# A change to a kernel

A Trainium2 kernel in Tile for eight cores. Each change is traced through the code before it is run; then its result is given, and at the end why.

## The inputs

From the reference program:

~~~python
D_MODEL = 1024
BATCH = 1
SEQ = 512
DEPTH = 1
DEC_BATCH = 1
DEC_SEQ = 1024
PAST_LEN = 128
MIX_DIM = D_MODEL
POOL_WINDOWS = (2, 4, 8, 16)
N_POOL_GROUPS = len(POOL_WINDOWS)
POOL_DIM = MIX_DIM // 2
POOL_GROUP_DIM = POOL_DIM // N_POOL_GROUPS
N_HEADS = 8
QK_NOPE_DIM = 64
QK_ROPE_DIM = 32
V_HEAD_DIM = 64
ATTN_DIM = N_HEADS * V_HEAD_DIM
Q_LORA_RANK = 384
KV_LORA_RANK = 256
ROPE_THETA = 10000.0
Q_BLOCK = 128
IN_PROJ_DIM = POOL_DIM + Q_LORA_RANK + KV_LORA_RANK + QK_ROPE_DIM
N_EXPERTS = 16
CAPACITY_FACTOR = 2
FFN_HIDDEN = 512
LN_EPS = 1e-5
RMS_EPS = 1e-6
DEEPNORM_ALPHA = (2.0 * DEPTH) ** 0.25
DEEPNORM_BETA = (8.0 * DEPTH) ** -0.25
kernel_name = "hybrid_pool_mla_expert_choice_encoder"
_drawn_inputs = setup_float32
def setup_float32(seed: int = 0) -> dict:
    key = jax.random.key(0)
    ks = jax.random.split(key, 24)
    f32 = jnp.float32
    L = DEPTH
    def nrm(k, shape, scale):
        return jax.random.normal(k, shape, f32) * scale
    return {
        "x_prompt": jax.random.normal(ks[0], (BATCH, SEQ, D_MODEL), f32),
        "x_sample": jax.random.normal(ks[1], (DEC_BATCH, DEC_SEQ, D_MODEL), f32),
        "ln_in_g": 1.0 + nrm(ks[2], (D_MODEL,), 0.02),
        "ln_in_b": nrm(ks[3], (D_MODEL,), 0.02),
        "w_in": nrm(ks[4], (L, D_MODEL, IN_PROJ_DIM), D_MODEL ** -0.5),
        "w_pool": nrm(ks[5], (L, N_POOL_GROUPS, POOL_GROUP_DIM, POOL_GROUP_DIM), POOL_GROUP_DIM ** -0.5),
        "pool_scale": 1.0 + nrm(ks[6], (L, POOL_DIM), 0.1),
        "q_norm_g": 1.0 + nrm(ks[7], (L, Q_LORA_RANK), 0.02),
        "w_uq": nrm(ks[8], (L, Q_LORA_RANK, N_HEADS * (QK_NOPE_DIM + QK_ROPE_DIM)), Q_LORA_RANK ** -0.5),
        "kv_norm_g": 1.0 + nrm(ks[9], (L, KV_LORA_RANK), 0.02),
        "w_ukv": nrm(ks[10], (L, KV_LORA_RANK, N_HEADS * (QK_NOPE_DIM + V_HEAD_DIM)), KV_LORA_RANK ** -0.5),
        "w_o": nrm(ks[11], (L, MIX_DIM, D_MODEL), MIX_DIM ** -0.5 * DEEPNORM_BETA),
        "ln1_g": 1.0 + nrm(ks[12], (L, D_MODEL), 0.02),
        "ln1_b": nrm(ks[13], (L, D_MODEL), 0.02),
        "w_router": nrm(ks[14], (L, D_MODEL, N_EXPERTS), D_MODEL ** -0.5),
        "w_gate": nrm(ks[15], (L, N_EXPERTS, D_MODEL, FFN_HIDDEN), D_MODEL ** -0.5),
        "w_up": nrm(ks[16], (L, N_EXPERTS, D_MODEL, FFN_HIDDEN), D_MODEL ** -0.5),
        "w_down": nrm(ks[17], (L, N_EXPERTS, FFN_HIDDEN, D_MODEL), FFN_HIDDEN ** -0.5 * DEEPNORM_BETA),
        "ln2_g": 1.0 + nrm(ks[18], (L, D_MODEL), 0.02),
        "ln2_b": nrm(ks[19], (L, D_MODEL), 0.02),
    }
def setup_float32(seed=0):
    import zlib
    import numpy as np
    out = dict(_drawn_inputs(seed))
    spreads = {}
    factors = {'ln_in_b': 2.879,
     'q_norm_g': 8.0,
     'kv_norm_g': 8.0,
     'ln2_g': 24.351,
     'ln2_b': 23.88,
     'pool_scale': 4.472,
     'ln1_g': 2.677,
     'ln1_b': 3.73}
    for name, (base, spread) in spreads.items():
        noise = np.random.default_rng([zlib.crc32(name.encode()), seed]).standard_normal(out[name].shape)
        drawn = base * np.exp(spread * noise) if base else spread * noise
        out[name] = __import__('jax').numpy.asarray(drawn.astype(out[name].dtype))
    for name, factor in factors.items():
        out[name] = (out[name] * factor).astype(out[name].dtype)
    return out
def setup_inputs():
    return {k: jnp.asarray(v).astype(jnp.bfloat16) for k, v in setup_float32(0).items()}
~~~

## The kernel

This version passes the check below. Parts that the changes do not touch are left out, as marked.

~~~python
import contextlib
import numpy as np
import concourse.bass as bass
from concourse import mybir
from concourse.libnrt import PhysicalAddress, get_dma_mask_from_physical, logical_to_physical_core_id
F32 = mybir.dt.float32
F16 = mybir.dt.float16
BF = mybir.dt.bfloat16
ALU = mybir.AluOpType
AF = mybir.ActivationFunctionType
AX = mybir.AxisListType
ALPHA = 2.0 ** 0.25
GROUPS = [list(range(8))]
CORE = ("core_a", "core_b", "hbm")
def input_shard_spec():
    return {
        "w_gate": (None, CORE, None, None),
        "w_up": (None, CORE, None, None),
        "w_down": (None, CORE, None, None),
    }
def _tables():
    inv = 1.0 / (10000.0 ** (np.arange(0, 32, 2, dtype=np.float64) / 32))
    rope = np.zeros((8, 128, 2, 192), np.float32)
    aux = np.ones((8, 4 * 192 + 222), np.float32)
    for p in range(8):
# ... lines 26 to 28 left out
        rope[p, :, 0] = np.tile(np.cos(ang), (8, 1))
        rope[p, :, 1] = np.tile(np.sin(ang), (8, 1))
# ... lines 31 to 42 left out
    return rope, aux, keyidx
def on_act(nt, e, i):
    return nt == 4 or e == 1
def route(arm, logical):
    r = logical % 8
    src, root = (PhysicalAddress.from_phys(logical_to_physical_core_id(c, arm.node_id_4), node_id=arm.node_id_4)
                 for c in (logical, logical - r))
    return r, root, get_dma_mask_from_physical(src.phys, root.phys)
def kernel(tc, ins, outs):
    nc = tc.nc
    pid = nc.sync.partition_id()
# ... lines 54 to 72 left out
    x1d = {"s": nc.dram_tensor("x1d_s", (8, 128, 1024), F16, kind="Internal"),
           "p": nc.dram_tensor("x1d_p", (8, 64, 1024), F16, kind="Internal")}
# ... lines 75 to 78 left out
    with contextlib.ExitStack() as ctx:
        W = ctx.enter_context(tc.sbuf_pool(name="W", bufs=1))
        A = ctx.enter_context(tc.sbuf_pool(name="A", bufs=1))
        T = ctx.enter_context(tc.sbuf_pool(name="T", bufs=2))
        cEA, cE1, cE2, cL, cG, cTP = (contextlib.ExitStack() for _ in range(6))
        EA = cEA.enter_context(tc.sbuf_pool(name="EA", bufs=1))
# ... lines 85 to 87 left out
        psum = {}
        def banks(nm, nbig, nsmall):
            cps.close()
            kw = {"reuse_waits": "tile"} if psum else {}
            psum["s"] = cps.enter_context(tc.psum_pool(name="PS" + nm, bufs=nsmall, **kw))
            if nbig:
                psum["b"] = cps.enter_context(tc.psum_pool(name="PB" + nm, bufs=nbig, **kw))
        def big(nm="big"):
            return psum["b"].tile([128, 1024], F32, tag="big", name=nm)
        def small(nm="small", dt=F32, n=512):
            return psum["s"].tile([128, n], dt, tag="small", name=nm)
        banks("0", 0, 8)
        xs, xp = ins["x_sample"], ins["x_prompt"]
        xA = E1.tile([128, 1024], BF, name="xA")
        xB = E1.tile([94, 1024], BF, name="xB")
        w_in = E1.tile([128, 8, 1184], BF, name="w_in_t")
        wv = ins["w_in"][0].rearrange("(k p) f -> p k f", p=128)
        def percol(nm, k, eng):
            h = ins[nm]
            src = h[:] if len(h.shape) == 1 else h[0, :]
            t = W.tile([128, k], BF, name=nm + "_c")
            eng.dma_start(out=t[:], in_=src.rearrange("(r p) -> p r", p=128))
            return t
        def f32(t, k, nm):
            f = W.tile([128, k], F32, name=nm)
            nc.gpsimd.tensor_copy(out=f[:], in_=t[:])
            return f
        ident = W.tile([128, 128], F16, name="ident")
# ... lines 116 to 125 left out
        w_ukv = E1.tile([128, 2, 1024], BF, name="w_ukv_t")
        nc.sync.dma_start(out=w_ukv[:], in_=ins["w_ukv"][0].rearrange("(k p) f -> p k f", p=128))
        rope = E1.tile([128, 2, 192], F32, name="rope")
        nc.sync.dma_start(out=rope[:], in_=rope_d[bass.ds(pid, 1)].rearrange("o p c t -> (o p) c t"))
        nc.sync.dma_start(out=w_in[:, :, 512:896], in_=wv[:, :, 512:896])
        w_uq = E1.tile([128, 3, 768], BF, name="w_uq_t")
        nc.sync.dma_start(out=w_uq[:], in_=ins["w_uq"][0].rearrange("(k p) f -> p k f", p=128))
        nc.sync.dma_start(out=w_in[:, :, 0:512], in_=wv[:, :, 0:512])
        aux = EA.tile([128, 990], F32, name="aux")
        nc.sync.dma_start(out=aux[:], in_=aux_d[bass.ds(pid, 1), :].to_broadcast([128, 990]))
        kidx = W.tile([128, 2], mybir.dt.int32, name="kidx")
        nc.sync.dma_start(out=kidx[:], in_=key_d[bass.ds(pid, 1)].rearrange("o p c -> (o p) c"))
        w_pool = EA.tile([128, 4, 128], BF, name="w_pool_t")
        nc.sync.dma_start(out=w_pool[:], in_=ins["w_pool"][0].rearrange("g c d -> c g d"))
        misct = W.tile([128, 176], F32, name="misct")
        nc.sync.dma_start(out=misct[:], in_=misc_d[:, :])
        sel = W.tile([6, 2, 128], F32, name="sel")
# ... lines 143 to 145 left out
        w_r = W.tile([128, 8, 16], BF, name="w_r_t")
        nc.sync.dma_start(out=w_r[:], in_=ins["w_router"][0].rearrange("(k p) f -> p k f", p=128))
        def bcast(nm, after):
            t = W.tile([128, 1024], BF, name=nm + "_t")
            nc.gpsimd.tensor_copy(out=t[0:1, 0:1], in_=after)
            h = ins[nm]
            src = h[:] if len(h.shape) == 1 else h[0, :]
            nc.sync.dma_start(out=t[:], in_=src.unsqueeze(0).to_broadcast([128, 1024]))
            return t
        tokc = W.tile([128, 8], F16, name="tokc")
        nc.sync.dma_start(out=tokc[:], in_=tok_d[:, :])
        w_o = W.tile([128, 8, 1024], BF, name="w_o_t")
        w_g = W.tile([128, 2, 8, 512], BF, name="w_g_t")
        w_u = W.tile([128, 2, 8, 512], BF, name="w_u_t")
        w_d = W.tile([128, 2, 4, 1024], BF, name="w_d_t")
        iota = misct[:, 0:128]
        onesq = W.tile([128, 128], BF, name="onesq")
        nc.vector.memset(onesq[:], 1.0)
        halves = W.tile([128, 2], BF, name="halves")
        nc.vector.memset(halves[:, 0:1], -1.0)
        nc.vector.memset(halves[:, 1:2], -0.5)
        zer = W.tile([128, 16], F16, name="zer")
        nc.vector.memset(zer[:], 0.0)
        mhalf = W.tile([128, 1], F32, name="mhalf")
        nc.vector.memset(mhalf[:], -0.5)
        warm = W.tile([128, 1], F32, name="warm")
        eps6 = W.tile([128, 1], F32, name="eps6")
        nc.vector.memset(eps6[:], 1e-6)
        eps96 = W.tile([128, 1], F32, name="eps96")
        nc.vector.memset(eps96[:], 96e-6)
        nc.scalar.activation(out=warm[:], in_=eps6[:], func=AF.Sqrt)
        def chunk(src, n, i):
            return src[i][:n] if isinstance(src, list) else src[:n, i * 512:(i + 1) * 512]
        def stats(src, n, eps=1e-5):
            st = T.tile([128, 2, 6], F32, tag="st", name="st")
            for i in range(2):
                nc.vector.bn_stats(out=st[:n, i], in_=chunk(src, n, i))
            mv = T.tile([128, 2], F32, tag="mv", name="mv")
            nc.vector.bn_aggr(out=mv[:n], in_=st[:n].rearrange("p a b -> p (a b)"))
            rs = T.tile([128, 2], F32, tag="rs", name="rs")
            nc.vector.tensor_scalar(out=rs[:n, 0:1], in0=mv[:n, 1:2], scalar1=eps, scalar2=None, op0=ALU.add)
            nc.gpsimd.tensor_tensor(out=rs[:n, 0:1], in0=rs[:n, 0:1], in1=mhalf[:n], op=ALU.pow)
            nc.vector.scalar_tensor_tensor(out=rs[:n, 1:2], in0=mv[:n, 0:1], scalar=-1.0, in1=rs[:n, 0:1],
                                           op0=ALU.mult, op1=ALU.mult)
            return rs
        def normalize(dst, src, rs, n):
            nc.scalar.activation(out=dst[:n, 0:512], in_=chunk(src, n, 0), func=AF.Identity,
                                 scale=rs[:n, 0:1], bias=rs[:n, 1:2])
            nc.vector.tensor_scalar(out=dst[:n, 512:1024], in0=chunk(src, n, 1), scalar1=rs[:n, 0:1],
                                    scalar2=rs[:n, 1:2], op0=ALU.mult, op1=ALU.add)
        def affine(i, dst, src, g, b):
            if i % 2:
                nc.vector.tensor_scalar(out=dst, in0=src, scalar1=g, scalar2=b, op0=ALU.mult, op1=ALU.add)
            else:
                nc.scalar.activation(out=dst, in_=src, func=AF.Identity, scale=g, bias=b)
        xnA = E1.tile([128, 1024], F16, name="xnA")
        xnB = E1.tile([128, 1024], F16, name="xnB")
# ... lines 203 to 207 left out
        xT = A.tile([128, 8, 222], F16, name="xT")
        for (src, n, o) in ((xnA, 128, 0), (xnB, 94, 128)):
# ... lines 210 to 217 left out
        N = 207
        def latent(col, n, gf, nm, post, eps):
            lat = E1.tile([128, n, N], F16, name=nm)
            ps = [small("lat") for _ in range(n)]
            sq = T.tile([128, 3, N], BF, tag="sq", name="sq")
# ... lines 223 to 231 left out
            rs = T.tile([128, N], F32, tag="rsl", name="rsl")
# ... lines 233 to 238 left out
        q_src = EA.tile([128, 6, 192], F16, name="q_src")
        k_src = EA.tile([128, 6, 192], F16, name="k_src")
        v_src = EA.tile([128, 4, 192], F16, name="v_src")
        def evac(dst, p, i):
            for d, s in ((dst[:, 0:128], p[:, 0:128]), (dst[:, 128:192], p[:, 143:207])):
                if i % 2:
                    nc.vector.tensor_copy(out=d, in_=s)
                else:
                    nc.scalar.copy(out=d, in_=s)
        def rope_pair(dst, p1, p2):
            ca, sa = rope[:, 0], rope[:, 1]
            for (o, a, b_, op) in ((dst[:, 4], p1, p2, ALU.subtract), (dst[:, 5], p2, p1, ALU.add)):
                t1 = T.tile([128, 192], F32, tag="r1", name="r1")
                t2 = T.tile([128, 192], F32, tag="r2", name="r2")
                for (t, p, tb) in ((t1, a, ca), (t2, b_, sa)):
                    nc.vector.tensor_tensor(out=t[:, 0:128], in0=p[:, 0:128], in1=tb[:, 0:128], op=ALU.mult)
                    nc.vector.tensor_tensor(out=t[:, 128:192], in0=p[:, 143:207], in1=tb[:, 128:192], op=ALU.mult)
                nc.gpsimd.tensor_tensor(out=o, in0=t1[:], in1=t2[:], op=op)
        wr2 = E1.tile([128, 8, 2, 128], BF, name="wr2")
        wk2 = E1.tile([128, 2, 8, 128], BF, name="wk2")
        wq2 = E1.tile([128, 3, 6, 128], BF, name="wq2")
# ... lines 260 to 284 left out
        qT = EA.tile([97, 8, 192], F16, name="qT")
        kT = EA.tile([97, 8, 192], F16, name="kT")
        vT = EA.tile([64, 8, 192], F16, name="vT")
        nc.gpsimd.memset(kT[96:97], 1.0)
        def xchg(pairs, stream, **kw):
            with tc.collective(replica_groups=GROUPS, shared_outs=[d for d, _ in pairs], sems=len(pairs),
                               stream=stream) as cc:
                incs = [cc.remote_dma_broadcast_einops(d, s, remote_sem=sem, **kw)
                        for (d, s), sem in zip(pairs, cc.sems)]
                for (d, s), sem, inc in zip(pairs, cc.sems, incs):
                    cc.wait_inc(sem, inc, acquire=[d])
        A2A = "R (S i) m t -> S (m i) R t"
        xchg([(kT[0:96], k_src[:]), (vT[:], v_src[:])], "kv", rearrange=A2A)
# ... lines 298 to 310 left out
        for g in range(4):
# ... lines 312 to 315 left out
            u = EA.tile([128, 222], F32, name="u%d" % g)
# ... lines 317 to 320 left out
        nc.sync.dma_start(out=w_o[:], in_=ins["w_o"][0].rearrange("(k p) f -> p k f", p=128))
        def load_expert(t, nm, e, after):
            nc.gpsimd.tensor_copy(out=t[0:1, e, 0, 0:1], in_=after)
            nc.sync.dma_start(out=t[:, e], in_=ins[nm][0, e].rearrange("(k p) f -> p k f", p=128))
# ... lines 325 to 327 left out
        g1, b1, g2, b2 = (bcast(x, us[1][0:1, 0:1]) for x in ("ln1_g", "ln1_b", "ln2_g", "ln2_b"))
        iotaw = W.tile([128, 1024], F16, name="iotaw")
        nc.gpsimd.tensor_copy(out=iotaw[0:1, 0:1], in_=us[1][0:1, 0:1])
        nc.sync.dma_start(out=iotaw[:], in_=iota_d[:, :].to_broadcast([128, 1024]))
        cE1.close()
        E2 = cE2.enter_context(tc.sbuf_pool(name="E2", bufs=1, reuse_waits="tile"))
        class Seq:
            pass
        banks("1", 3, 2)
        seqs = {}
        def prepare(nm, n):
# ... lines 339 to 342 left out
            else:
                cp = [E2.tile([r, 512], F16, name=x) for (x, r) in (("qp", 97), ("kp", 97), ("vp", 64))]
# ... lines 345 to 348 left out
            z.vA = E2.tile([128, z.nq, 65], F16, name="vA" + nm)
            nc.vector.memset(z.vA[:, :, 64:65], 1.0)
            z.mz = E2.tile([128, z.nq, 97], F16, name="mz" + nm)
            nc.gpsimd.memset(z.mz[:], 0.0)
            z.pT = E2.tile([128, z.nq, z.L], F16, name="pT" + nm)
# ... lines 354 to 357 left out
        prepare("s", 128)
        def row_max(z, i):
            p = big("s")
            for c in range(z.L // 512):
                nc.tensor.matmul(p[:, c * 512:(c + 1) * 512], lhsT=z.q[0:96, i],
                                 rhs=z.k[0:96, c * 4:(c + 1) * 4, :], start=True, stop=True)
            nc.vector.tensor_reduce(out=z.mz[:, i, 96:97], in_=p[:, 0:z.L], axis=AX.X, op=ALU.max, negate=True)
            pr = small("mr")
            nc.tensor.matmul(pr[0:97, 0:128], lhsT=z.mz[:, i], rhs=ident[:], start=True, stop=True)
            nc.scalar.copy(out=z.q[96:97, i], in_=pr[96:97, 0:128])
        def probs(z, h, i):
            p = big("st")
            for c in range(2):
                nc.tensor.matmul(p[:, c * 512:(c + 1) * 512], lhsT=z.k[0:97, 2 * i + c],
                                 rhs=z.q[0:97, h * 4:(h + 1) * 4, :], start=True, stop=True)
            nc.scalar.activation(out=z.pT[:, 2 * i:2 * i + 2, h * 512:(h + 1) * 512],
                                 in_=p[:].rearrange("p (c t) -> p c t", c=2), func=AF.Exp)
        def values(nm, lo, hi):
            z = seqs[nm]
            n = z.n
            for s in range(lo, hi):
                for i in range(z.nq):
                    nc.tensor.matmul(z.po[0:n, s * 128:s * 128 + 65], lhsT=z.pT[:, i, s * n:(s + 1) * n],
                                     rhs=z.vA[:, i], start=i == 0, stop=i == z.nq - 1)
            po3 = z.po[0:n].rearrange("p (s d) -> p s d", s=8)
            nc.vector.reciprocal(out=z.rec[:, lo:hi], in_=po3[:, lo:hi, 64])
            nc.vector.tensor_tensor(out=z.o_src[:, lo:hi], in0=po3[:, lo:hi, 0:64],
                                    in1=z.rec[:, lo:hi].unsqueeze(2).to_broadcast([n, hi - lo, 64]), op=ALU.mult)
        pscf = W.tile([128, 4], F32, name="pscf")
        nc.gpsimd.tensor_scalar(out=pscf[:], in0=psc_[:], scalar1=1 / ALPHA, scalar2=1.0, op0=ALU.mult, op1=ALU.mult)
        def pool_project(g):
            p2 = small("pl")
            nc.tensor.matmul(p2[:, 0:192], lhsT=w_pool[:, g], rhs=dbs[g][:], start=True, stop=True)
            nc.scalar.activation(out=mixT[:, g], in_=p2[:, 0:192], func=AF.Copy, scale=pscf[:, g:g + 1])
        S = seqs["s"]
# ... lines 393 to 398 left out
        P = seqs["p"]
        for nm, z in seqs.items():
            z.o_src = E2.tile([z.n, 8, 64], F16, name="o_src" + nm)
            z.rec = E2.tile([z.n, 8], F32, name="rec" + nm)
            z.o_all = A.tile([z.n, 8, 64], F16, name="o_all" + nm)
        mixT = A.tile([128, 4, 192], F16, name="mixT")
        dbs = []
        for g in range(4):
            cur = us[g]
            lo, hi = 1, 222
            for s in range(g + 1):
                nx = EA.tile([128, 222], F32, tag="s%d" % s, name="s%d" % s)
# ... lines 411 to 418 left out
            d = EA.tile([128, 192], F32, tag="d", name="d")
            db = EA.tile([128, 192], F16, name="db%d" % g)
# ... lines 421 to 430 left out
        wrg = W.tile([128, 8, 16], F16, name="wrg")
        wrb = W.tile([128, 8, 16], F16, name="wrb")
# ... lines 433 to 437 left out
        ones16 = W.tile([128, 128], F16, name="ones16")
        nc.vector.memset(ones16[:], 1.0)
        identb = W.tile([128, 128], BF, name="identb")
        nc.vector.tensor_copy(out=identb[:], in_=ident[:])
        sel16 = W.tile([6, 2, 128], BF, name="sel16")
# ... lines 443 to 445 left out
        S.po = big("po")
# ... lines 447 to 450 left out
        OA = "R t S d -> S t R d"
# ... lines 452 to 459 left out
        L = cL.enter_context(tc.sbuf_pool(name="L", bufs=1, reuse_waits="tile"))
        banks("2", 0, 8)
        for (nm, off) in (("s", 0), ("p", 128)):
            z = seqs[nm]
            n = z.n
            z.aT = A.tile([128, 4, n], F16, name="aT" + nm)
            z.pm = pm = [small("mix"), small("mix")]
            for j in range(4):
                for c in range(2):
                    nc.tensor.matmul(pm[c][0:n], lhsT=mixT[:, j, off:off + n], rhs=w_o[:, j, c * 512:(c + 1) * 512],
                                     start=j == 0, stop=False)
            xo = 0 if nm == "s" else 143
            for k in range(8):
                nc.tensor.matmul(pm[k // 4][0:n, k % 4 * 128:(k % 4 + 1) * 128], lhsT=xT[:, k, xo:xo + n], rhs=ident[:],
                                 start=False, stop=False)
            p = small("at", F16, 1024)
            of = z.o_all[:].rearrange("t r d -> t (r d)")
            for j in range(4):
                nc.tensor.transpose(p[:, j * 128:j * 128 + n], of[:, j * 128:(j + 1) * 128], ident[0:n, 0:n])
            nc.vector.tensor_scalar(out=z.aT[:], in0=p[:, 0:512].rearrange("p (j t) -> p j t", j=4)[:, :, 0:n],
                                    scalar1=1 / ALPHA, scalar2=None, op0=ALU.mult)
            for c in range(2):
                cs = slice(c * 512, (c + 1) * 512)
                for j in range(4):
                    nc.tensor.matmul(pm[c][0:n], lhsT=z.aT[:, j], rhs=w_o[:, 4 + j, cs], start=False, stop=j == 3)
        for (nm, off) in (("s", 0), ("p", 128)):
            z = seqs[nm]
            n = z.n
            pm = z.pm
            z.x1 = A.tile([n, 1024], F16, name="x1" + nm)
            normalize(z.x1, pm, stats(pm, n, 1e-5 / ALPHA ** 2), n)
        for (nm, off) in (("s", 0), ("p", 128)):
            z = seqs[nm]
            n = z.n
            x1T = A.tile([128, 8, n], F16, name="x1T" + nm)
            ps = [small("x1t", F16, 1024) for _ in range(2)]
            for k in range(8):
                nc.tensor.transpose(ps[k // 4][:, k % 4 * 128:k % 4 * 128 + n], z.x1[:, k * 128:(k + 1) * 128],
                                    ident[0:n, 0:n])
            p3 = [p[:, 0:512].rearrange("p (k t) -> p k t", k=4)[:, :, 0:n] for p in ps]
            nc.scalar.copy(out=x1T[:, 0:4], in_=p3[0])
            nc.vector.tensor_copy(out=x1T[:, 4:8], in_=p3[1])
            z.pl = pl = small("lg")
            for k in range(8):
                nc.tensor.matmul(pl[0:n, 0:16], lhsT=ones16[:, 0:n], rhs=wrb[:, k], start=k == 0, stop=False)
            for k in range(8):
                nc.tensor.matmul(pl[0:n, 0:16], lhsT=x1T[:, k], rhs=wrg[:, k], start=False, stop=k == 7)
        for (nm, off) in (("s", 0), ("p", 128)):
# ... lines 508 to 510 left out
            nmx = T.tile([128, 1], F32, tag="nmx", name="nmx")
            nc.vector.tensor_reduce(out=nmx[:n], in_=pl[0:n, 0:16], axis=AX.X, op=ALU.max, negate=True)
            ex = T.tile([128, 16], F32, tag="ex", name="ex")
            sm = T.tile([128, 1], F32, tag="sm", name="sm")
            nc.scalar.activation(out=ex[:n], in_=pl[0:n, 0:16], func=AF.Exp, bias=nmx[:n], accum_out=sm[:n])
            od = T.tile([128, 16], F32, tag="od", name="od")
# ... lines 517 to 525 left out
            parts = T.tile([128, 3, 16], BF, tag="parts", name="parts")
            rem = od
            for c in range(3):
                nc.vector.tensor_copy(out=parts[:n, c], in_=rem[:n])
                if c < 2:
                    nr = T.tile([128, 16], F32, tag="rem%d" % c, name="rem%d" % c)
                    nc.vector.tensor_tensor(out=nr[:n], in0=rem[:n], in1=parts[:n, c], op=ALU.subtract)
                    rem = nr
            asrc = A.tile([16, 3, n], BF, name="asrc" + nm)
            p = small("ap", BF, 1024)
            for c in range(3):
                nc.tensor.transpose(p[0:16, c * 128:c * 128 + n], parts[:n, c], identb[0:n, 0:n])
            nc.vector.tensor_copy(out=asrc[:], in_=p[0:16, 0:384].rearrange("p (c t) -> p c t", c=3)[:, :, 0:n])
            z.rows = A.tile([6, 8, n], BF, name="rows" + nm)
            xchg([(z.rows[:], asrc[:])], "a" + nm, rearrange="R (S e) c t -> S (e c) R t")
        for nm in ("s", "p"):
            xchg([(x1d[nm][:, :, :], seqs[nm].x1[:])], "a" + nm, repeat="R p f -> S R p f")
        banks("3", 2, 4)
        G = cG.enter_context(tc.sbuf_pool(name="G", bufs=1, reuse_waits="tile"))
        GC = cG.enter_context(tc.sbuf_pool(name="GC", bufs=4, reuse_waits="tile"))
        GR = G
        xe = L.tile([128, 8, 384], F16, name="xe")
        def gate_of(dst, hi, lo):
            nc.vector.tensor_scalar(out=dst, in0=hi, scalar1=lo, scalar2=1 / ALPHA, op0=ALU.add, op1=ALU.mult)
        for (nm, off, mo) in (("s", 0, 128), ("p", 128, 160)):
            z = seqs[nm]
            n = z.n
            rf = z.rows[:].rearrange("p r t -> p (r t)")
            LEN, nt = z.L, z.nq
            cols = G.tile([128, nt, 2], F32, name="cols" + nm)
            ncols = G.tile([128, nt, 2], F32, name="ncols" + nm)
            gate = G.tile([128, nt, 2], F32, name="gate" + nm)
# ... lines 558 to 566 left out
        for (nm, off, mo) in (("s", 0, 128), ("p", 128, 160)):
# ... lines 568 to 573 left out
            cnt = z.cnt = G.tile([128, nt, 2], F32, name="cnt" + nm)
# ... lines 575 to 581 left out
            for i in range(nt):
                for e in range(2):
                    a = i * 128
                    C = GC.tile([128, 1024], BF, tag="C", name="C")
# ... lines 586 to 596 left out
        for (nm, off, mo) in (("s", 0, 128), ("p", 128, 160)):
# ... lines 598 to 600 left out
            rank = G.tile([128, nt, 2], F32, name="rank" + nm)
# ... lines 602 to 609 left out
            val = G.tile([128, nt, 5], F16, name="val" + nm)
# ... lines 611 to 615 left out
            S_ = G.tile([128, nt, 2, cap], F16, name="S" + nm)
# ... lines 617 to 621 left out
            if nm == "s":
                for e in range(2):
                    for j in range(nt):
                        nc.tensor.matmul(pv[:, e * 8:e * 8 + 5], lhsT=S_[:, j, e], rhs=val[:, j],
                                         start=j == 0, stop=j == nt - 1)
            else:
                for j in range(nt):
                    nc.tensor.matmul(pv[:, 0:5], lhsT=S_[:, j].rearrange("p e s -> p (e s)"), rhs=val[:, j],
                                     start=j == 0, stop=j == nt - 1)
            ne = 2 if nm == "s" else 1
            pvs = G.tile([128, ne, 8], F32, name="pvs" + nm)
            nc.vector.tensor_copy(out=pvs[:, :, 0:5], in_=pv[:, 0:ne * 8].rearrange("p (e c) -> p e c", c=8)[:, :, 0:5])
            idx = G.tile([128, ne], mybir.dt.uint32, name="idx" + nm)
            nc.vector.tensor_copy(out=idx[:], in_=pvs[:, :, 0])
            z.rows_x = []
            for e in range(ne):
                r = GR.tile([128, 1024], F16, name="gx%s%d" % (nm, e))
                nc.gpsimd.indirect_dma_start(r[:], None, x1d[nm][:, :, :].rearrange("r p f -> (r p) f"),
                                             bass.IndirectOffsetOnAxis(ap=idx[:, e:e + 1], axis=0))
                z.rows_x.append(r)
            z.gt = L.tile([128, ne], F32, name="gt" + nm)
            if nm == "s":
                for e in range(2):
                    gate_of(z.gt[:, e:e + 1], pvs[:, e, 1 + 2 * e:2 + 2 * e], pvs[:, e, 2 + 2 * e:3 + 2 * e])
            else:
                for e in range(2):
                    r = slice(e * 64, e * 64 + 64)
                    gate_of(z.gt[r], pvs[r, 0, 1 + 2 * e:2 + 2 * e], pvs[r, 0, 2 + 2 * e:3 + 2 * e])
            z.st = L.tile([128, ne, LEN], F16, name="st" + nm)
            z.pvs = pvs
        for nm in ("s", "p"):
            z = seqs[nm]
            if nm == "s":
                for h in range(4):
                    p = small("xe", F16, 1024)
                    for k in range(2):
                        for e in range(2):
                            o = (k * 2 + e) * 128
                            nc.tensor.transpose(p[:, o:o + 128], z.rows_x[e][:, (h * 2 + k) * 128:(h * 2 + k + 1) * 128],
                                                ident[:])
                    for k in range(2):
                        kk = h * 2 + k
# ... lines 664 to 666 left out
            else:
                for h in range(4):
                    p = small("xe", F16, 1024)
                    for k in range(2):
                        kk = h * 2 + k
                        nc.tensor.transpose(p[:, k * 128:(k + 1) * 128], z.rows_x[0][:, kk * 128:(kk + 1) * 128],
                                            ident[:])
                    for k in range(2):
                        kk = h * 2 + k
                        affine(h, xe[:, kk, 128:256], p[:, k * 128:(k + 1) * 128], g1c[:, kk:kk + 1],
                               b1c[:, kk:kk + 1])
        for nm in ("s", "p"):
            z = seqs[nm]
            for e in range(2 if nm == "s" else 1):
                nc.vector.tensor_scalar(out=z.st[:, e], in0=iotaw[:, 0:z.L], scalar1=z.pvs[:, e, 0:1], scalar2=None,
                                        op0=ALU.is_equal)
        for nm in ("s", "p"):
            z = seqs[nm]
            n = z.n
            z.ax1 = L.tile([n, 1024], F16, name="ax1" + nm)
            for c in range(2):
                cs = slice(c * 512, (c + 1) * 512)
                nc.gpsimd.tensor_copy(out=z.ax1[0:1, c * 512:c * 512 + 1], in_=seqs["p"].gt[0:1, 0:1])
                nc.gpsimd.tensor_tensor(out=z.ax1[:, cs], in0=z.x1[:, cs], in1=g1[:n, cs], op=ALU.mult)
                nc.gpsimd.tensor_tensor(out=z.ax1[:, cs], in0=z.ax1[:, cs], in1=b1[:n, cs], op=ALU.add)
        cG.close()
        ys = L.tile([128, 2, 1024], BF, name="ys")
        yp = L.tile([128, 1024], BF, name="yp")
        hTs = []
        for e in range(2):
            hT = L.tile([128, 4, 192], BF, name="hT%d" % e)
            for f in range(4):
                pg, pu = small("pg"), small("pu")
                for (p, w) in ((pg, w_g), (pu, w_u)):
                    for k in range(8):
                        nc.tensor.matmul(p[:, 0:192], lhsT=w[:, e, k, f * 128:(f + 1) * 128], rhs=xe[:, k, e * 192:(e + 1) * 192],
                                         start=k == 0, stop=k == 7)
                sg = T.tile([128, 192], F32, tag="sg", name="sg")
                nc.scalar.activation(out=sg[:], in_=pg[:, 0:192], func=AF.Silu)
                nc.vector.tensor_tensor(out=hT[:, f], in0=sg[:], in1=pu[:, 0:192], op=ALU.mult)
            hTs.append(hT)
        for e in range(2):
            pd = [small("pd"), small("pd")]
            for c in range(2):
                for f in range(4):
                    nc.tensor.matmul(pd[c][:], lhsT=hTs[e][:, f, e * 64:e * 64 + 128],
                                     rhs=w_d[:, e, f, c * 512:(c + 1) * 512], start=f == 0, stop=f == 3)
            gt = seqs["s"].gt[:, e:e + 1]
            nc.scalar.activation(out=ys[:, e, 0:512], in_=pd[0][:], func=AF.Copy, scale=gt)
            nc.vector.tensor_scalar(out=ys[:, e, 512:1024], in0=pd[1][:], scalar1=gt, scalar2=None,
                                    op0=ALU.mult)
        TP = cTP.enter_context(tc.sbuf_pool(name="TP", bufs=1, reuse_waits="tile"))
        for nm in ("s", "p"):
            z = seqs[nm]
            n = z.n
            if nm == "p":
                for e in range(2):
                    pd = [small("pd"), small("pd")]
                    r = slice(e * 64, e * 64 + 64)
                    for c in range(2):
                        for f in range(4):
                            nc.tensor.matmul(pd[c][r], lhsT=hTs[e][:, f, (1 - e) * 128:(1 - e) * 128 + 64],
                                             rhs=w_d[:, e, f, c * 512:(c + 1) * 512], start=f == 0, stop=f == 3)
                    nc.vector.tensor_scalar(out=yp[r, 0:512], in0=pd[0][r], scalar1=z.gt[r], scalar2=None,
                                            op0=ALU.mult)
                    nc.scalar.activation(out=yp[r, 512:1024], in_=pd[1][r], func=AF.Copy, scale=z.gt[r])
            z.part = L.tile([n, 2, 8, 512], BF, tag="big" + nm, name="part" + nm)
            z.recv = TP.tile([n, 2, 8, 512], BF, name="recv" + nm)
            for c in range(2):
                cs = slice(c * 512, (c + 1) * 512)
                for jj in range(4):
                    d = z.part[:, c, 2 * jj:2 * jj + 2]
                    if nm == "s":
                        p = big("cb")
                        for h in range(2):
                            j = 2 * jj + h
                            for e in range(2):
                                nc.tensor.matmul(p[:, h * 512:(h + 1) * 512], lhsT=z.st[:, e, j * 128:(j + 1) * 128],
                                                 rhs=ys[:, e, cs], start=e == 0, stop=e == 1)
                        pairs = [(d, p[:].rearrange("p (h t) -> p h t", h=2))]
                    else:
                        p = small("cb")
                        nc.tensor.matmul(p[:], lhsT=z.st[:, 0, jj * 128:(jj + 1) * 128], rhs=yp[:, cs],
                                         start=True, stop=True)
                        pairs = [(d[:, h], p[h * 64:(h + 1) * 64]) for h in range(2)]
                    for (dst, src) in pairs:
                        if jj % 2:
                            nc.vector.tensor_copy(out=dst, in_=src)
                        else:
                            nc.scalar.copy(out=dst, in_=src)
                xchg([(z.recv[:, c], z.part[:, c])], "r%s%d" % (nm, c), rearrange="R p S d -> S p R d")
        for nm in ("s", "p"):
            z = seqs[nm]
            n = z.n
            pf = [small("pf"), small("pf")]
            for c in range(2):
                cs = slice(c * 512, (c + 1) * 512)
                nc.tensor.matmul(pf[c][0:n], lhsT=ident[0:n, 0:n], rhs=z.ax1[:, cs], start=True, stop=False)
                for r in range(8):
                    nc.tensor.matmul(pf[c][0:n], lhsT=identb[0:n, 0:n], rhs=z.recv[:, c, r], start=False, stop=r == 7)
            yn = TP.tile([n, 1024], F16, name="yn" + nm)
            normalize(yn, pf, stats(pf, n, 1e-5 / ALPHA ** 2), n)
            y = yn[:].bitcast(BF)
            for c in range(2):
                cs = slice(c * 512, (c + 1) * 512)
                eng = nc.vector if c else nc.vector
                eng.tensor_tensor(out=yn[:, cs], in0=yn[:, cs], in1=g2[:n, cs], op=ALU.mult)
                eng.tensor_tensor(out=y[:, cs], in0=yn[:, cs], in1=b2[:n, cs], op=ALU.add)
            yall = L.tile([n, 8, 1024], BF, tag="big" + nm, name="yall" + nm)
            o = outs[1] if nm == "s" else outs[0]
            with tc.collective(replica_groups=GROUPS, shared_outs=[yall[:]], sems=2, stream="y" + nm) as cc:
                for arm in tc.SwitchCoreId([mybir.EngineType.Pool, mybir.EngineType.SP], n=256):
                    r, root, mask = route(arm, arm.logical)
                    cc.remote_dma(yall[:, r], y, remote_sem=cc.sems[r // 4], pid=root.pnc, routing_id=root.rid,
                                  dma_engine_mask=mask)
                    if r == 0:
                        for h in range(2):
                            total = sum(bin(route(arm, arm.logical + q)[2]).count("1") for q in range(h * 4, h * 4 + 4))
                            v = yall[:, h * 4:h * 4 + 4]
                            cc.wait_inc(cc.sems[h], total, acquire=[v])
                            nc.sync.dma_start(out=o[0, h * 4 * n:(h + 1) * 4 * n].rearrange("(r p) f -> p r f", p=n),
                                              in_=v)
        cTP.close()
        cL.close()
~~~

## The check

Each version is built for the chip and then run in the instruction-level simulator with its race detector on. The run must end, and the outputs must be finite and agree with the reference within bounds. A version can fail by a data race, a semaphore race, a deadlock, NaN or inf, wrong values, a read of memory that it has not written, or a refusal by the build. The simulator fills memory that was never written with NaN and refuses most reads of bytes that still belong to an earlier tile. Tile gives a tile its slot at its first write; tiles of one tag take their slots in the order in which the code first writes them, while other ready work may be reordered; a deadlock over slots is found when the kernel is built.

## Change 1, to the kernel above

~~~diff
--- before.py
+++ after.py
@@ -478,19 +478,18 @@
                 nc.tensor.transpose(p[:, j * 128:j * 128 + n], of[:, j * 128:(j + 1) * 128], ident[0:n, 0:n])
             nc.vector.tensor_scalar(out=z.aT[:], in0=p[:, 0:512].rearrange("p (j t) -> p j t", j=4)[:, :, 0:n],
                                     scalar1=1 / ALPHA, scalar2=None, op0=ALU.mult)
-            for c in range(2):
-                cs = slice(c * 512, (c + 1) * 512)
-                for j in range(4):
-                    nc.tensor.matmul(pm[c][0:n], lhsT=z.aT[:, j], rhs=w_o[:, 4 + j, cs], start=False, stop=j == 3)
         for (nm, off) in (("s", 0), ("p", 128)):
             z = seqs[nm]
             n = z.n
             pm = z.pm
+            for j in range(4):
+                for c in range(2):
+                    m = nc.tensor.matmul(pm[c][0:n], lhsT=z.aT[:, j], rhs=w_o[:, 4 + j, c * 512:(c + 1) * 512],
+                                         start=False, stop=j == 3)
+                    if nm == "p" and j == 0:
+                        tc.keep_in_program_order(m)
             z.x1 = A.tile([n, 1024], F16, name="x1" + nm)
             normalize(z.x1, pm, stats(pm, n, 1e-5 / ALPHA ** 2), n)
-        for (nm, off) in (("s", 0), ("p", 128)):
-            z = seqs[nm]
-            n = z.n
             x1T = A.tile([128, 8, n], F16, name="x1T" + nm)
             ps = [small("x1t", F16, 1024) for _ in range(2)]
             for k in range(8):
@@ -543,7 +542,6 @@
         banks("3", 2, 4)
         G = cG.enter_context(tc.sbuf_pool(name="G", bufs=1, reuse_waits="tile"))
         GC = cG.enter_context(tc.sbuf_pool(name="GC", bufs=4, reuse_waits="tile"))
-        GR = G
         xe = L.tile([128, 8, 384], F16, name="xe")
         def gate_of(dst, hi, lo):
             nc.vector.tensor_scalar(out=dst, in0=hi, scalar1=lo, scalar2=1 / ALPHA, op0=ALU.add, op1=ALU.mult)
@@ -635,7 +633,7 @@
             nc.vector.tensor_copy(out=idx[:], in_=pvs[:, :, 0])
             z.rows_x = []
             for e in range(ne):
-                r = GR.tile([128, 1024], F16, name="gx%s%d" % (nm, e))
+                r = (G if nm == "s" else L).tile([128, 1024], F16, name="gx%s%d" % (nm, e))
                 nc.gpsimd.indirect_dma_start(r[:], None, x1d[nm][:, :, :].rearrange("r p f -> (r p) f"),
                                              bass.IndirectOffsetOnAxis(ap=idx[:, e:e + 1], axis=0))
                 z.rows_x.append(r)
@@ -649,7 +647,7 @@
                     gate_of(z.gt[r], pvs[r, 0, 1 + 2 * e:2 + 2 * e], pvs[r, 0, 2 + 2 * e:3 + 2 * e])
             z.st = L.tile([128, ne, LEN], F16, name="st" + nm)
             z.pvs = pvs
-        for nm in ("s", "p"):
+        def expert_in(nm):
             z = seqs[nm]
             if nm == "s":
                 for h in range(4):
@@ -675,6 +673,7 @@
                         kk = h * 2 + k
                         affine(h, xe[:, kk, 128:256], p[:, k * 128:(k + 1) * 128], g1c[:, kk:kk + 1],
                                b1c[:, kk:kk + 1])
+        expert_in("s")
         for nm in ("s", "p"):
             z = seqs[nm]
             for e in range(2 if nm == "s" else 1):
@@ -690,101 +689,125 @@
                 nc.gpsimd.tensor_tensor(out=z.ax1[:, cs], in0=z.x1[:, cs], in1=g1[:n, cs], op=ALU.mult)
                 nc.gpsimd.tensor_tensor(out=z.ax1[:, cs], in0=z.ax1[:, cs], in1=b1[:n, cs], op=ALU.add)
         cG.close()
+        TP = cTP.enter_context(tc.sbuf_pool(name="TP", bufs=1, reuse_waits="tile"))
         ys = L.tile([128, 2, 1024], BF, name="ys")
         yp = L.tile([128, 1024], BF, name="yp")
-        hTs = []
-        for e in range(2):
-            hT = L.tile([128, 4, 192], BF, name="hT%d" % e)
+        def expert(nm, e):
+            n = seqs[nm].n
+            a = (256 if nm == "s" else 192) * e + (0 if nm == "s" or e else 128)
+            hT = L.tile([128, 4, n], BF, name="hT%s%d" % (nm, e))
             for f in range(4):
                 pg, pu = small("pg"), small("pu")
                 for (p, w) in ((pg, w_g), (pu, w_u)):
                     for k in range(8):
-                        nc.tensor.matmul(p[:, 0:192], lhsT=w[:, e, k, f * 128:(f + 1) * 128], rhs=xe[:, k, e * 192:(e + 1) * 192],
-                                         start=k == 0, stop=k == 7)
-                sg = T.tile([128, 192], F32, tag="sg", name="sg")
-                nc.scalar.activation(out=sg[:], in_=pg[:, 0:192], func=AF.Silu)
-                nc.vector.tensor_tensor(out=hT[:, f], in0=sg[:], in1=pu[:, 0:192], op=ALU.mult)
-            hTs.append(hT)
+                        m = nc.tensor.matmul(p[:, 0:n], lhsT=w[:, e, k, f * 128:(f + 1) * 128], rhs=xe[:, k, a:a + n],
+                                             start=k == 0, stop=k == 7)
+                        if nm == "p" and k == 0:
+                            tc.keep_in_program_order(m)
+                sg = T.tile([128, 128], F32, tag="sg", name="sg")
+                nc.scalar.activation(out=sg[:, 0:n], in_=pg[:, 0:n], func=AF.Silu)
+                nc.vector.tensor_tensor(out=hT[:, f], in0=sg[:, 0:n], in1=pu[:, 0:n], op=ALU.mult)
+            return hT
+        hTs = [expert("s", e) for e in range(2)]
         for e in range(2):
             pd = [small("pd"), small("pd")]
             for c in range(2):
                 for f in range(4):
-                    nc.tensor.matmul(pd[c][:], lhsT=hTs[e][:, f, e * 64:e * 64 + 128],
-                                     rhs=w_d[:, e, f, c * 512:(c + 1) * 512], start=f == 0, stop=f == 3)
+                    nc.tensor.matmul(pd[c][:], lhsT=hTs[e][:, f], rhs=w_d[:, e, f, c * 512:(c + 1) * 512],
+                                     start=f == 0, stop=f == 3)
             gt = seqs["s"].gt[:, e:e + 1]
             nc.scalar.activation(out=ys[:, e, 0:512], in_=pd[0][:], func=AF.Copy, scale=gt)
             nc.vector.tensor_scalar(out=ys[:, e, 512:1024], in0=pd[1][:], scalar1=gt, scalar2=None,
                                     op0=ALU.mult)
-        TP = cTP.enter_context(tc.sbuf_pool(name="TP", bufs=1, reuse_waits="tile"))
-        for nm in ("s", "p"):
-            z = seqs[nm]
-            n = z.n
-            if nm == "p":
+        z = seqs["s"]
+        z.part = L.tile([128, 2, 8, 512], BF, tag="bigs", name="parts_")
+        z.recv = TP.tile([128, 2, 8, 512], BF, name="recvs")
+        for c in range(2):
+            for jj in range(4):
+                p = big("cb")
+                for h in range(2):
+                    j = 2 * jj + h
+                    for e in range(2):
+                        nc.tensor.matmul(p[:, h * 512:(h + 1) * 512], lhsT=z.st[:, e, j * 128:(j + 1) * 128],
+                                         rhs=ys[:, e, c * 512:(c + 1) * 512], start=e == 0, stop=e == 1)
+                eng = nc.vector.tensor_copy if jj % 2 else nc.scalar.copy
+                eng(out=z.part[:, c, 2 * jj:2 * jj + 2], in_=p[:].rearrange("p (h t) -> p h t", h=2))
+            xchg([(z.recv[:, c], z.part[:, c])], "rs%d" % c, rearrange="R p S d -> S p R d")
+        expert_in("p")
+        hTp = [expert("p", e) for e in range(2)]
+        z = seqs["p"]
+        pd = [[small("pd") for e in range(2)] for c in range(2)]
+        for c in range(2):
+            for f in range(4):
                 for e in range(2):
-                    pd = [small("pd"), small("pd")]
-                    r = slice(e * 64, e * 64 + 64)
-                    for c in range(2):
-                        for f in range(4):
-                            nc.tensor.matmul(pd[c][r], lhsT=hTs[e][:, f, (1 - e) * 128:(1 - e) * 128 + 64],
-                                             rhs=w_d[:, e, f, c * 512:(c + 1) * 512], start=f == 0, stop=f == 3)
-                    nc.vector.tensor_scalar(out=yp[r, 0:512], in0=pd[0][r], scalar1=z.gt[r], scalar2=None,
-                                            op0=ALU.mult)
-                    nc.scalar.activation(out=yp[r, 512:1024], in_=pd[1][r], func=AF.Copy, scale=z.gt[r])
-            z.part = L.tile([n, 2, 8, 512], BF, tag="big" + nm, name="part" + nm)
-            z.recv = TP.tile([n, 2, 8, 512], BF, name="recv" + nm)
-            for c in range(2):
-                cs = slice(c * 512, (c + 1) * 512)
-                for jj in range(4):
-                    d = z.part[:, c, 2 * jj:2 * jj + 2]
-                    if nm == "s":
-                        p = big("cb")
-                        for h in range(2):
-                            j = 2 * jj + h
-                            for e in range(2):
-                                nc.tensor.matmul(p[:, h * 512:(h + 1) * 512], lhsT=z.st[:, e, j * 128:(j + 1) * 128],
-                                                 rhs=ys[:, e, cs], start=e == 0, stop=e == 1)
-                        pairs = [(d, p[:].rearrange("p (h t) -> p h t", h=2))]
-                    else:
-                        p = small("cb")
-                        nc.tensor.matmul(p[:], lhsT=z.st[:, 0, jj * 128:(jj + 1) * 128], rhs=yp[:, cs],
-                                         start=True, stop=True)
-                        pairs = [(d[:, h], p[h * 64:(h + 1) * 64]) for h in range(2)]
-                    for (dst, src) in pairs:
-                        if jj % 2:
-                            nc.vector.tensor_copy(out=dst, in_=src)
-                        else:
-                            nc.scalar.copy(out=dst, in_=src)
-                xchg([(z.recv[:, c], z.part[:, c])], "r%s%d" % (nm, c), rearrange="R p S d -> S p R d")
+                    nc.tensor.matmul(pd[c][e][e * 64:e * 64 + 64], lhsT=hTp[e][:, f],
+                                     rhs=w_d[:, e, f, c * 512:(c + 1) * 512], start=f == 0, stop=f == 3)
+        for e in range(2):
+            r = slice(e * 64, e * 64 + 64)
+            nc.vector.tensor_scalar(out=yp[r, 0:512], in0=pd[0][e][r], scalar1=z.gt[r], scalar2=None, op0=ALU.mult)
+            nc.scalar.activation(out=yp[r, 512:1024], in_=pd[1][e][r], func=AF.Copy, scale=z.gt[r])
+        z.part = TP.tile([128, 8, 512], BF, name="partp")
+        z.recv = TP.tile([128, 8, 512], BF, name="recvp")
+        for c in range(2):
+            cr = slice(c * 64, c * 64 + 64)
+            for jj in range(4):
+                p = small("cb")
+                nc.tensor.matmul(p[:], lhsT=z.st[:, 0, jj * 128:(jj + 1) * 128], rhs=yp[:, c * 512:(c + 1) * 512],
+                                 start=True, stop=True)
+                for h in range(2):
+                    eng = nc.vector.tensor_copy if jj % 2 else nc.scalar.copy
+                    eng(out=z.part[cr, 2 * jj + h], in_=p[h * 64:(h + 1) * 64])
+            xchg([(z.recv[cr], z.part[cr])], "rp%d" % c, rearrange="R p S d -> S p R d")
         for nm in ("s", "p"):
             z = seqs[nm]
             n = z.n
             pf = [small("pf"), small("pf")]
             for c in range(2):
-                cs = slice(c * 512, (c + 1) * 512)
-                nc.tensor.matmul(pf[c][0:n], lhsT=ident[0:n, 0:n], rhs=z.ax1[:, cs], start=True, stop=False)
+                nc.tensor.matmul(pf[c][0:n], lhsT=ident[0:n, 0:n], rhs=z.ax1[:, c * 512:(c + 1) * 512],
+                                 start=True, stop=False)
+            if nm == "s":
+                for c in range(2):
+                    for r in range(8):
+                        nc.tensor.matmul(pf[c][:], lhsT=identb[:], rhs=z.recv[:, c, r], start=False, stop=r == 7)
+            else:
                 for r in range(8):
-                    nc.tensor.matmul(pf[c][0:n], lhsT=identb[0:n, 0:n], rhs=z.recv[:, c, r], start=False, stop=r == 7)
+                    for c in range(2):
+                        cr = slice(c * 64, c * 64 + 64)
+                        nc.tensor.matmul(pf[c][0:64], lhsT=identb[cr, cr], rhs=z.recv[cr, r], start=False, stop=r == 7)
+            st = T.tile([128, 2, 6], F32, tag="st", name="st")
+            for c in range(2):
+                nc.vector.bn_stats(out=st[:n, c], in_=pf[c][:n])
+            mv = T.tile([128, 2], F32, tag="mv", name="mv")
+            nc.vector.bn_aggr(out=mv[:n], in_=st[:n].rearrange("p a b -> p (a b)"))
+            rs = T.tile([128, 2], F32, tag="rs", name="rs")
+            nc.vector.tensor_scalar(out=rs[:n, 0:1], in0=mv[:n, 1:2], scalar1=1e-5 / ALPHA ** 2, scalar2=None, op0=ALU.add)
+            nc.gpsimd.tensor_tensor(out=rs[:n, 0:1], in0=rs[:n, 0:1], in1=mhalf[:n], op=ALU.pow)
+            xm = TP.tile([128, 2, 512], F32, tag="xm", name="xm" + nm)[:n]
             yn = TP.tile([n, 1024], F16, name="yn" + nm)
-            normalize(yn, pf, stats(pf, n, 1e-5 / ALPHA ** 2), n)
             y = yn[:].bitcast(BF)
             for c in range(2):
+                nc.vector.scalar_tensor_tensor(out=xm[:, c], in0=pf[c][:n], scalar=mv[:n, 0:1],
+                                               in1=g2[:n, c * 512:(c + 1) * 512], op0=ALU.subtract, op1=ALU.mult)
+            for c in range(2):
                 cs = slice(c * 512, (c + 1) * 512)
-                eng = nc.vector if c else nc.vector
-                eng.tensor_tensor(out=yn[:, cs], in0=yn[:, cs], in1=g2[:n, cs], op=ALU.mult)
-                eng.tensor_tensor(out=y[:, cs], in0=yn[:, cs], in1=b2[:n, cs], op=ALU.add)
+                nc.scalar.activation(out=yn[:, cs], in_=xm[:, c], func=AF.Copy, scale=rs[:n, 0:1])
+                nc.vector.tensor_tensor(out=y[:, cs], in0=yn[:, cs], in1=b2[:n, cs], op=ALU.add)
             yall = L.tile([n, 8, 1024], BF, tag="big" + nm, name="yall" + nm)
             o = outs[1] if nm == "s" else outs[0]
             with tc.collective(replica_groups=GROUPS, shared_outs=[yall[:]], sems=2, stream="y" + nm) as cc:
                 for arm in tc.SwitchCoreId([mybir.EngineType.Pool, mybir.EngineType.SP], n=256):
                     r, root, mask = route(arm, arm.logical)
-                    cc.remote_dma(yall[:, r], y, remote_sem=cc.sems[r // 4], pid=root.pnc, routing_id=root.rid,
-                                  dma_engine_mask=mask)
                     if r == 0:
+                        cc.wait_entry_barrier(synchronizes=[yall[:, 1:8]])
+                        nc.sync.dma_start(out=o[0, 0:n], in_=y)
                         for h in range(2):
-                            total = sum(bin(route(arm, arm.logical + q)[2]).count("1") for q in range(h * 4, h * 4 + 4))
-                            v = yall[:, h * 4:h * 4 + 4]
+                            lo, hi = max(1, h * 4), h * 4 + 4
+                            total = sum(bin(route(arm, arm.logical + q)[2]).count("1") for q in range(lo, hi))
+                            v = yall[:, lo:hi]
                             cc.wait_inc(cc.sems[h], total, acquire=[v])
-                            nc.sync.dma_start(out=o[0, h * 4 * n:(h + 1) * 4 * n].rearrange("(r p) f -> p r f", p=n),
-                                              in_=v)
+                            nc.sync.dma_start(out=o[0, lo * n:hi * n].rearrange("(r p) f -> p r f", p=n), in_=v)
+                    else:
+                        cc.remote_dma(yall[:, r], y, remote_sem=cc.sems[r // 4], pid=root.pnc, routing_id=root.rid,
+                                      dma_engine_mask=mask)
         cTP.close()
         cL.close()
~~~

### Trace

1. Hunks in order.
 - (a) Attention half of `w_o`: moved into the second loop, j outer and c inner, touching `pm`, `z.aT`; `keep_in_program_order` on p's j == 0. The second and third loops are merged.
 - (b) `GR` removed; `gxp0` goes to pool L instead of G.
 - (c) The transposes of gathered rows become `expert_in`, called for "s" before and "p" after `cG.close()`.
 - (d) TP opens earlier. `expert(nm, e)` replaces the 192-column FFN; hT is split; `sg` becomes [128,128].
 - (e) s combine runs first. p uses `pd` [2][2], with `partp` and `recvp` of [128,8,512] in TP, column half c on partitions 64c.
 - (f) Final sum: p reads `recv[cr, r]` with `identb[cr, cr]`. The normalisation is rewritten with `xm`.
 - (g) The root sends nothing to itself, stores `y` directly, and waits for r = 1..7.

2. (a) PSUM slots under `banks("2", 0, 8)`. First writes: mix s, mix s, at s, mix p, mix p, at p make six; x1t s takes seven and eight; lg s is the ninth. Does lg s wait for something behind p's held matmul? The tiles of s are free after `z.aT` and `normalize` of s, none of which needs p's `w_o` product. x1t p then needs two more, also from s tiles or at p, and lg p one. No cycle. `pm` of p stays open across other groups, but every one is in its own 2 KiB bank, so no `start=True` clears its bits. Its last write is still j == 3 with stop, before `stats(pm, ...)`. The sum is the same terms.

3. (b), (c) Does `expert_in("p")` read a closed pool? `z.rows_x[0]` for p is now `(G if nm == "s" else L).tile(...)`, so L, which closes at the end. `pvs` is in G, but both `z.st` comparisons remain before `cG.close()`. `z.gt`, `z.st` and `xe` are in L. The index tile is read by the gather, traced before the close. The printed text has no other use of `GR`; lines 558 to 621 are partly left out.

4. (d) Columns of `xe`. s, e=0: a = 0; s, e=1: a = 256; p, e=0: 0+128 = 128; p, e=1: 192+0 = 192. The old ranges were 0:192 and 192:384, with down-projection slices `e*64:e*64+128`: 0:128 for e=0, and 192+64 = 256 up to 384 for e=1. For p the old slices were 128:192 and 192:256. All four agree. hT names are `hTs0, hTs1, hTp0, hTp1`, distinct under bufs=1. `sg[:, 0:n]` is written before it is read.

5. (e) PSUM in `banks("3", 2, 4)`: four small banks. `pd` for p takes exactly four: c0e0, c0e1, c1e0, c1e1, first written in that order. Their readers are `tensor_scalar` for c=0 and `activation` for c=1, each freeing a slot before cb needs one. Each pd tile is written and read only on e*64..e*64+63, so its other half is not read. VectorE and ScalarE read different banks. `yp` is complete on 128 partitions before cb multiplies K = 128.

6. (e) Combine for p: jj = 0 gives cores 0 and 1, jj = 1 gives 2 and 3, jj = 3 gives 6 and 7, into `z.part[cr, 2*jj+h]`. For c=0 partitions 0-63 are sent, for c=1 partitions 64-127. Both halves of `recvp` are filled by their own exchanges, "rp0" and "rp1", each waiting with `acquire=[d]`. Copies start at 0 or 64 on both sides.

7. (e) SBUF space, tail phase, bytes per partition. W: four weights 65536, broadcasts 8192, iotaw 2048, other printed tiles about 4300, small columns about 500: about 80600. A: 20064. T with two buffers: about 9340. L: xe 6144, gxp 2048, gates 64, st 5120, ax1 4096, ys 4096, yp 2048, hT 3072, bigs 16384, bigp 16384, that is 59456. TP: recvs 16384, partp 8192, recvp 8192, xm 4096, yn 4096, that is 40960. Sum about 210400, against 224 − 16, about 208 KiB, the usable size the Trainium skill's SBUF page gives. It fits by about 2.5 KiB, but lines that declare W tiles are left out, so a small doubt remains. The phase grows by about 5.5 KiB.

8. (f) Does p's sum use rows that match? c=0: `identb[0:64, 0:64]` and `recv[0:64, r]`; c=1: `identb[64:128, 64:128]`, an identity block, with `recv[64:128, r]`. Output `pf[c][0:64]`. The values are right.

9. (f) Row tiles in one bank: `pf[1]` for p is first written by `ident[0:n, 0:n]` with `ax1`, rows 0-63, and then by rows 64-127. The Trainium skill's PSUM page says TensorE writes from different row tiles into one bank at the same time collide. Can the two overlap? Program order is ident c0, ident c1, r0 c0, r0 c1. The c0 product between them uses the same rows 0-63 as ident c1, so it streams behind it, with N = 512 on both. The TensorE page says matmuls start and end in program order, so r0 c1 starts no earlier than r0 c0, which starts once ident c1 has streamed. From then on c0 stays on bank `pf[0]` and c1 on `pf[1]`. A drain edge remains as the margin, and r0 c1 additionally waits for the "rp1" exchange, whereas `ax1` was ready long before. An overlap does not follow from the code, though no explicit wait separates them.

10. (f) Normalisation: `(pf - mean) * g2` into `xm`, times `rs`, plus `b2`. This equals the old `((pf*rs - mean*rs) * g2) + b2`. One PSUM input per VectorE instruction; `mv` and `g2` start at partition 0. `rs[:, 1:2]` is unwritten and unread. `xm` shares one slot: p's first write waits for s's two activations, which do not need p. `yn` and its bitcast `y` have the same element size, each element read before it is overwritten, and the sum goes through F16 at a magnitude near a hundred.

11. (g) Semaphores. r = 1..3 increment `cc.sems[0]`, r = 4..7 `cc.sems[1]`. For h=0, lo = 1, hi = 4, and total sums mask bits for q = 1, 2, 3; for h=1, q = 4..7. Both match the senders exactly, since the r = 0 send is gone. Does anyone read `yall[:, 0]`? v is `yall[:, 1:4]` and `yall[:, 4:8]`; no. Rows stored are 0:n from `y`, n:4n, 4n:8n, which tile the output.

12. (g) Does the root still declare its buffer ready? `shared_outs=[yall[:]]` at the collective's opening is unchanged; the root no longer sends, and `cc.wait_entry_barrier(synchronizes=[yall[:, 1:8]])` stands in its arm as its wait for the entry barrier, with the region that peers write. yall s reuses the `parts_` slot in tag "bigs", after the exchange that reads it; yall p is now alone in "bigp". The local store reads `y` after both additions through the tile's dependency.

13. Weighing: columns, counts, lifetimes and slots close. The riskiest new access is `pf[1]` of p written from rows 64-127 after rows 0-63; `r` outer and `c` inner places a product on rows 0-63 between, which closes it by in-order start and end. Second is SBUF space, which fits in the printed total with little left. A pass is the forecast; a bank conflict, then a space refusal, are the alternatives.

Verdict before the run: it passes the check (chance of passing: 69 in 100).

### Result

The version failed with a data race.

~~~text
concourse.bass_interp.WorkerRaceCondition: Worker process crashed during simulation: 2 (exit code 1), 3 (exit code 1), 4 (exit code 1), 5 (exit code 1), 6 (exit code 1), 7 (exit code 1)
Worker 2 raised bass_rust.PsumBankConflict: PSUM bank conflict (core 1): PE WRITE(pf_2447) and the earlier PE WRITE(pf_2447) both use PSUM bank 1, partitions 0-31, and nothing orders them: the earlier instruction is PE instruction #1794 and engine PE is only synchronized with PE instructions through #1754. PSUM collision: two Tensor Engine matmuls from different row tiles (stationary operands at SBUF partitions 0 and 64, tiling mode 64x64) write the same PSUM bank quadrant (partitions 0-63 and 0-63) without ordering. The PE array runs different row tiles of one tiling mode concurrently; on trn [cut]
Prior Instruction I-2449 :  PE Matmult wait:S[Pool_88]>=100 out=[dt.float32@pf_2447_set:[[512, 64], [1, 512]]] in=[dt.float16@ax1p_1463_set+512:[[1024, 64], [1, 512]], dt.float16@ident_117_set:[[128, 64], [1, 64]]] start_tensor_calc=True stop_tensor_calc=False tile_size=(64, 64) tile_position=(0, 0) ldweights=False  layer=timed_kernel
Current Instruction I-2451 :  PE Matmult wait:S[DMAHOSTGEN2_88]>=112 out=[dt.float32@pf_2447_set:[[512, 64], [1, 512]]] in=[dt.bfloat16@recvp_1946_set+262144:[[4096, 64], [1, 512]], dt.bfloat16@identb_781_set+8256:[[128, 64], [1, 64]]] start_tensor_calc=False stop_tensor_calc=False tile_size=(64, 64) tile_position=(64, 0) ldweights=False  layer=timed_kernel
Prior Instruction Traceback:
File "kernel.py", line 766, in kernel
nc.tensor.matmul(pf[c][0:n], lhsT=ident[0:n, 0:n], rhs=z.ax1[:, c * 512:(c + 1) * 512],
~~~

## Trying a fix

The message sets two TensorE writes of `pf_2447` in bank 1 against each other: prior I-2449, `ident` with `ax1p` at +512, row tile (0, 0), and current I-2451, `identb` at +8256 with `recvp`, row tile (64, 0). These are `pf[1]` of p. The change set this off by receiving column half 1 on partitions 64-127 and summing it with `identb[cr, cr]`, while the `ax1` product stayed on rows 0-63. Step 9 held the pair apart by issue order, but different row tiles run concurrently and nothing orders these two; #1754 is short of #1794. The explanation is cut after "on trn". A repair must give each bank one row tile. Moving p's second `ax1` half to partitions 64-127 keeps the packed exchange. The other printed sums each use one row tile.

~~~diff
--- before.py
+++ after.py
@@ -683,10 +683,10 @@
             z = seqs[nm]
             n = z.n
-            z.ax1 = L.tile([n, 1024], F16, name="ax1" + nm)
+            z.ax1 = L.tile([128, 1024], F16, name="ax1" + nm)
             for c in range(2):
                 cs = slice(c * 512, (c + 1) * 512)
                 nc.gpsimd.tensor_copy(out=z.ax1[0:1, c * 512:c * 512 + 1], in_=seqs["p"].gt[0:1, 0:1])
-                nc.gpsimd.tensor_tensor(out=z.ax1[:, cs], in0=z.x1[:, cs], in1=g1[:n, cs], op=ALU.mult)
-                nc.gpsimd.tensor_tensor(out=z.ax1[:, cs], in0=z.ax1[:, cs], in1=b1[:n, cs], op=ALU.add)
+                nc.gpsimd.tensor_tensor(out=z.ax1[:n, cs], in0=z.x1[:, cs], in1=g1[:n, cs], op=ALU.mult)
+                nc.gpsimd.tensor_tensor(out=z.ax1[:n, cs], in0=z.ax1[:n, cs], in1=b1[:n, cs], op=ALU.add)
         cG.close()
         TP = cTP.enter_context(tc.sbuf_pool(name="TP", bufs=1, reuse_waits="tile"))
@@ -762,7 +762,10 @@
             z = seqs[nm]
             n = z.n
+            if nm == "p":
+                nc.vector.tensor_copy(out=z.ax1[64:128, 512:1024], in_=z.ax1[0:64, 512:1024])
             pf = [small("pf"), small("pf")]
             for c in range(2):
-                nc.tensor.matmul(pf[c][0:n], lhsT=ident[0:n, 0:n], rhs=z.ax1[:, c * 512:(c + 1) * 512],
+                ar = slice(c * 64, c * 64 + 64) if nm == "p" else slice(0, 128)
+                nc.tensor.matmul(pf[c][0:n], lhsT=ident[ar, ar], rhs=z.ax1[ar, c * 512:(c + 1) * 512],
                                  start=True, stop=False)
             if nm == "s":
~~~

Every product into `pf[0]` of p now uses rows 0-63, and every one into `pf[1]` uses rows 64-127, so no bank sees two row tiles. The copied half is complete before its product through the tile's dependency, and both identity blocks are diagonal. `ax1p` takes the same 2048 bytes per partition as before, so space is unchanged. The remaining risk lies behind this fault, in the root's new entry barrier and local store. Chance of passing: 82 in 100.

The patched version passed the check.

The pass confirms that mixed row tiles in `pf[1]` were the fault, and that the entry barrier and local store hid no second one; the patched version was not run on a chip. It cures the fault: each `pf` bank of p now has one row tile. "A repair must give each bank one row tile" is too strict: a semaphore wait between the two row tiles' writes would also have ordered them. The packed receive stays; the price is one VectorE copy that `pf[1]`'s first product waits for. No other printed place needs mending.

## Why change 1 failed

The deciding rule is in the Trainium skill's PSUM page: different row tiles must not write one PSUM bank at once, and software must order them. Before the change, p's `ax1` and `recv` products both used rows `0:n`, one row tile, for which queue order is enough. The hazard is a chip one too: the page reports error 1004 at four or more fp32 columns per matmul, and these have 512. Whether these two would overlap on a chip was not run.

The trace in hindsight. Step 9 reached the exact pair and the rule, then closed it with "r0 c1 starts no earlier than r0 c0, which starts once ident c1 has streamed". Start order and end order do not separate two matmuls on different row tiles, which can be in the array together. The step itself conceded "no explicit wait separates them", which was the finding. The intervening product on rows 0-63 is no wait, and the later arrival of "rp1" orders nothing against the `ax1` product. Printed `ident[0:n, 0:n]` against `identb[cr, cr]` on one `pf[c][0:64]` was enough.

Step 13 repeated the argument and rested the forecast on it. Step 7's total rests partly on unprinted tiles and decided nothing: the failing version reached the simulator, and the patched version passed. Step 10 errs in "the sum goes through F16": the product is held in F16 in `yn`, but the sum with `b2` is written through `y`, which is `yn[:].bitcast(BF)`. This decided nothing.

To carry over. When a change moves a matmul to operands at another start partition, check that every matmul of one tiling mode into that PSUM bank and quadrant uses the same row tile, or that a wait or an explicit drain separates those that do not. TensorE program order is not that wait.
